# A change to a kernel

A Trainium2 kernel in raw Bass. Each change is traced through the code before it is run; then its result is given, and at the end why.

## The inputs

From the reference program:

~~~python
D_MODEL = 1024
BATCH = 1
SEQ = 512
DEPTH = 2
CHUNK = 64
Q_BLOCK = 128
EPS = 1e-6
NEG = -1e30
FOX_HEADS = 4
FOX_DIM = 64
DIFF_HEADS = 4
DIFF_QK = 64
DIFF_V = 2 * DIFF_QK
MLA_HEADS = 4
MLA_NOPE = 64
MLA_ROPE = 32
MLA_V = 64
MLA_Q_RANK = 256
MLA_KV_RANK = 128
ROPE_THETA = 10000.0
D_FF = 2816
CONV_W = 3
MIX_WIDTH = FOX_HEADS * FOX_DIM + DIFF_HEADS * DIFF_V + MLA_HEADS * MLA_V
IN_SIZES = (FOX_HEADS * FOX_DIM, FOX_HEADS * FOX_DIM, FOX_HEADS * FOX_DIM, FOX_HEADS,
            DIFF_HEADS * 2 * DIFF_QK, DIFF_HEADS * 2 * DIFF_QK, DIFF_HEADS * DIFF_V,
            MLA_Q_RANK, MLA_KV_RANK, MLA_ROPE)
IN_COLS = sum(IN_SIZES)
GRID_W = 64
CTX_LEN = 256
N_MIXERS = 4
F32 = jnp.float32
ML_HEADS = 4
ML_DK = 256
ML_DV = 512
ML_QK = ML_HEADS * ML_DK
ML_INNER = ML_HEADS * ML_DV
ML_CHUNK = 64
ML_SPLITS = (ML_QK, 2 * ML_QK, 2 * ML_QK + ML_INNER, 2 * ML_QK + 2 * ML_INNER, 2 * ML_QK + 3 * ML_INNER)
ML_PROJ = 2 * ML_QK + 3 * ML_INNER + 4 * ML_HEADS
def setup_inputs(seed=0):
    out = dict(first_inputs(seed))
    for name, value in second_inputs(seed + 1).items():
        if name != "x":
            out[name + "_2"] = value
    return out
def setup_inputs(seed=0):
    import zlib
    import numpy as np
    out = dict(_drawn_inputs(seed))
    spreads = {}
    factors = {'diff_norm_g': 3.795,
     'q_norm_g': 8.0,
     'kv_norm_g': 8.0,
     'ln2_g': 2.869,
     'conv_b': 2.844,
     'final_g': 2.731,
     'ada_b_2': 4.021,
     'norm_g_2': 8.0,
     'ml_head_g_2': 8.0,
     'at_q_g_2': 8.0,
     'at_k_g_2': 8.0,
     'at_sink_2': 8.0}
    for name, (base, spread) in spreads.items():
        noise = np.random.default_rng([zlib.crc32(name.encode()), seed]).standard_normal(out[name].shape)
        drawn = base * np.exp(spread * noise) if base else spread * noise
        out[name] = __import__('jax').numpy.asarray(drawn.astype(out[name].dtype))
    for name, factor in factors.items():
        out[name] = (out[name] * factor).astype(out[name].dtype)
    return out
~~~

## The kernel

This version passes the check below. Parts that the changes do not touch are left out, as marked.

~~~python
from contextlib import ExitStack
import math
import numpy as np
import concourse.bass as bass
from concourse import mybir
F32 = mybir.dt.float32
F32R = mybir.dt.float32r
ALU = mybir.AluOpType
ACT = mybir.ActivationFunctionType
AX_X = mybir.AxisListType.X
P = 128
D = 1024
# ... lines 13 to 125 left out
ASB, ATT, ATV, AKR, AKH, AKL, AQS, APT, AZ = 0, 4096, 5504, 7040, 8576, 10112, 11648, 15744, 20864
# ... lines 127 to 175 left out
def program(nc, wts, prm, tab1, tab3, xt, ct, cv, out, known):
# ... lines 177 to 196 left out
    with ExitStack() as ctx:
# ... lines 198 to 346 left out
        apt = arena[:, APT:APT + 5120].rearrange("p (a k h b) -> p a k h b", a=2, k=5, h=4)
# ... lines 348 to 375 left out
        before = {t: (order[i - 1] if i else None) for i, t in enumerate(order)}
# ... lines 377 to 412 left out
        def _(pe):
            sems = {"act": act_done, "dve": dve_done, "pool": pool_done}
            readers = {}
            def claim(banks, *reader):
                for b in banks:
                    if b in readers and readers[b] != reader:
                        pe.wait_ge(sems[readers[b][0]], at(*readers[b]))
                    readers[b] = reader
# ... lines 421 to 494 left out
            def stir(b, n, by=idn):
                if b in readers:
                    reader = readers.pop(b)
                    pe.wait_ge(sems[reader[0]], at(*reader))
                for _ in range(n):
                    nc.tensor.matmul(ps[:, b, 0:128], by, by, start=True, stop=True)
            def norm(tag):
# ... lines 502 to 507 left out
                claim([b], "act", "ln", tag)
                chain(ps[:, b, :w], [(ones[:], scratch(tag)[1][:, :w])], ("norm", tag))
            pe.wait_ge(pool_done, at("pool", "ones"))
            for l in range(DEPTH):
                if l == 0:
                    stir(6, 24, ones[:])
                def h_ready(k):
                    pe.wait_ge(dve_done, at("dve", "hl", ("ln1", l), k))
                for m in range(2):
                    claim([m], "dve", "cn", l, m)
# ... lines 518 to 520 left out
                claim([2], "dve", "cn", l, 2)
                claim([3], "dve", "kr", l)
# ... lines 523 to 527 left out
                def tile_part(x, n, b, k0, kn):
                    (u, _, _, v), = views((x, l, n))
                    if k0 == 0:
                        claim([b], "dve", x + "l", l, n)
                    product(ps[:, b, :], lat(slice(0, 128)), [(u, k0, kn, [r[:, k0:k0 + kn, :] for r in v])],
                            *([(x, l, n), ("used", u)] if k0 + kn == KT else []), start=k0 == 0, stop=k0 + kn == KT)
                def value_tile(j, t, b, k0=0, kn=KT):
                    us = views(("v", l, j))
                    if k0 == 0:
                        claim([b], "act", "v", l, j, t)
# ... lines 538 to 547 left out
                claim([4], "dve", "rsc", l)
# ... lines 549 to 556 left out
                def turn_out(k, b, *blocks):
                    claim([b], "dve", "ot", l, k, blocks[-1] // 3)
# ... lines 559 to 568 left out
                def out_part(part, m, b):
# ... lines 570 to 572 left out
                    claim([b], "dve", *name)
# ... lines 574 to 576 left out
                def fill1(s):
# ... lines 578 to 582 left out
                    if s in MV_STEPS:
# ... lines 584 to 587 left out
                        claim([6], "act", "mv", l, x)
# ... lines 589 to 594 left out
                    if s in MQ_STEPS:
# ... lines 596 to 601 left out
                        claim([b], "dve", "mq", l, r)
                        chain(ps[:, b, :], [(w[:, k, 128 * r:128 * r + 128], cn[:, k, :]) for k in range(2)],
                              ("mq", l, r), *([("used", n)] if r == 3 else []))
                    if s in MK_STEPS:
# ... lines 606 to 608 left out
                        claim([b], "act", "mk", l, h)
# ... lines 610 to 619 left out
                for s in range(nu + 4):
                    if s < nu:
# ... lines 622 to 636 left out
                        claim([s % 3], "dve", "sm", l, s)
# ... lines 638 to 645 left out
                    if u in TASK_NO:
# ... lines 647 to 652 left out
                        claim([3 + tb], *(("act",) if tb else ("dve",)), "pt", l, u)
# ... lines 654 to 658 left out
                    if u in TASK_NO:
# ... lines 660 to 666 left out
                        claim([5], "dve", "o", l, u)
# ... lines 668 to 683 left out
                for j in range(FT):
                    for i in range(2):
                        claim([up_bank(2 * j + i)], "dve", "conv", l, 2 * j + i)
# ... lines 687 to 692 left out
                for j in range(4):
                    b = 2 * (j % 2)
                    for i in range(2):
                        claim([b + i], "dve", "xd", l, 2 * j + i)
# ... lines 697 to 706 left out
            def claim_pair(p, *reader):
                claim([2 * p, 2 * p + 1], *reader)
# ... lines 709 to 712 left out
            for i in range(2):
                claim([2 * i, 2 * i + 1], "act", "mqk", 0, i)
# ... lines 715 to 720 left out
            claim([4, 5], "dve", "glf")
# ... lines 722 to 773 left out
            def values(h):
# ... lines 775 to 778 left out
                for x in range(4):
                    unit(us, x, outs, lambda t: claim([banks[t]], "act", "mv2", h, t))
# ... lines 781 to 851 left out
            def mixed_out(f, j, half, ready=None):
# ... lines 853 to 859 left out
                                     rows(side(i), lambda k, c=c: g_hs[f][:, k - 8 * f, c],
                                          lambda k, c=c: g_ls[:, k - 8 * f, c]), [(nm, f, m)]))
                def claimed(n):
                    m, b = 2 * j + n // 2, 2 * MO_PAIRS[f][(2 * j + n // 2) % 4]
                    claim([b + n % 2], "dve", ("xmc", "xml")[n % 2], f, m)
                if ready is None:
                    unit(us, half, outs, claimed)
                    return
                u, k0, kn, v = us[half]
                for i in range(kn):
                    ready(k0 + i)
                    part = [(u, k0 + i, 1, [r[:, i:i + 1, :] for r in v])]
                    for n, (dst, pairs, names_) in enumerate(outs):
                        end = i == kn - 1
                        product(dst, pairs, part, *(names_ if end else []),
                                *([("used", u)] if end and n == 3 else []), start=False, stop=end)
            for h in range(ML_H):
                if h:
                    project_qk(h, 0)
                    head_norm(h - 1)
                project_qk(h, 1)
                if h == 2:
                    pe.wait_ge(dve_done, at("dve", "gl", 7))
                    for j, half in MO_ORDER[0]:
                        mixed_out(0, j, half)
                values(h)
                scores(h)
                gate_tile(4 * h, 1, 2)
                weight_sums(h)
                gate_tile(4 * h + 1, 1, 2)
                weight_rows(h)
                gate_tile(4 * h + 2, 1, 2)
                gate_tile(4 * h + 3, 0, 3)
                head_rows(h)
            pe.wait_ge(dve_done, at("dve", "gl", 11))
            mixed_out(1, 0, 0)
            head_norm(3)
            mixed_out(1, 1, 0)
            mixed_out(1, 0, 1, lambda k: pe.wait_ge(dve_done, at("dve", "gl", k)))
            for j, half in MO_ORDER[1][3:6]:
                mixed_out(1, j, half)
            def last_mixed(nm, c, x, i, *more):
                us = [views(("mo", 1, 3, n))[0] for n in range(2)]
                b = 2 * MO_PAIRS[1][2 + i] + (nm == "xml")
                if x == 0:
                    claim([b], "dve", nm, 1, 6 + i)
                product(ps[:, b, 0:c.stop - c.start],
                        rows(side(i), lambda k: g_hs[1][:, k - 8, c], lambda k: g_ls[:, k - 8, c]), [us[x]],
                        *([(nm, 1, 6 + i)] if x else []), *([("used", us[x][0])] if i and nm == "xmc" else []),
                        start=x == 0, stop=x == 1)
            for x in range(2):
                for i in range(2):
                    last_mixed("xml", slice(TC, TA), x, i)
            last_mixed("xmc", slice(0, TC), 0, 0)
            last_mixed("xmc", slice(0, TC), 0, 1)
            last_mixed("xmc", slice(0, TC), 1, 0)
            norm(("mL", 1))
            last_mixed("xmc", slice(0, TC), 1, 1)
            stir(0, 8)
            def ha_ready(k):
                pe.wait_ge(dve_done, at("dve", "hl", ("mL", 1), k))
            for t in range(NT):
                claim([t], "act", "aq", 0, t)
            project(("aq", 0), [(ps[:, t, 0:256], lat_toks(t), [("aq", 0, t)]) for t in range(NT)], ha_ready)
            norm(("mC", 1))
            turns = [2, 3, 4, 5, 0, 1]
            for j in range(2):
                def ready_kv(x, j=j):
                    if j == 0 and x == 4:
                        for m in range(KT):
                            pe.wait_ge(dve_done, at("dve", "hl", ("mC", 1), m))
                    claim([4 * (1 - j) + x % 4], "act", "akv", j, turns[x])
                project(("akv", j), [(ps[:, 4 * (1 - j) + x % 4, 0:256], ctx_toks(t) if t < 2 else lat_toks(t - 2),
                                      [("akv", j, t)]) for x, t in enumerate(turns)], claims=ready_kv)
            def turn_keys(g, part, b):
                claim([b], "dve", "ktl", g, part)
                if part == 0:
                    pe.wait_ge(dve_done, at("dve", "kr2"))
                for x in range(2 if part else 4):
                    last = nc.tensor.transpose(ps[:, b, 128 * x:128 * x + 128],
                                               akr[:, 4 * part + x, 128 * (g // 2):128 * (g // 2) + 128], idn)
                last.then_inc(pe_done, tick("pe", ("kt", g, part)))
# ... lines 942 to 947 stand in the diff
                last.then_inc(pe_done, tick("pe", ("qt", g, t)))
            def gate_half(g, i, half, b):
                us = views(("az", g))
                if half == 0:
                    claim([b], "act", "az", 2 * g + i)
                names_ = [("az", 2 * g + i)] if half else []
                names_ += [("used", us[half][0])] if i else []
                product(ps[:, b, :], lat(side(i)), [us[half]], *names_, start=half == 0, stop=half == 1)
            gate_half(0, 0, 0, 6)
            gate_half(0, 0, 1, 6)
            turn_keys(0, 0, 0)
            turn_keys(0, 1, 1)
            for t in range(NT):
                turn_queries(0, t, 2 + t)
            gate_half(0, 1, 0, 7)
            gate_half(0, 1, 1, 7)
            def out_part(m, b, k0, *names_, start, stop):
                (u, first, kn, v), = views(("ao", m // 2, k0 // 4))
                o, n = k0 - first, 4 if k0 == 0 or (start and stop) else 2
                product(ps[:, b, :], lat(side(m % 2)), [(u, k0, n, [r[:, o:o + n, :] for r in v])],
                        *names_, *([("used", u)] if m % 2 and stop else []), start=start, stop=stop)
            def fill(s):
                g, r = divmod(s, 16)
                if g < AT_KV - 1:
                    n = g + 1
                    if r in AQ_STEPS:
                        t, us = AQ_STEPS.index(r), views(("aq", n))
                        claim([7], "act", "aq", n, t)
                        product(ps[:, 7, 0:256], lat_toks(t), us, ("aq", n, t),
                                *([("used", x[0]) for x in us] if t == NT - 1 else []))
                    if r == 5:
                        turn_keys(n, 0, 6)
                    if r == 9:
                        turn_keys(n, 1, 6)
                    if r in AZ_STEPS:
                        i, half = divmod(AZ_STEPS.index(r), 2)
                        gate_half(n, i, half, 7)
                    for t, b in QT_STEPS.get(r, []):
                        turn_queries(n, t, b)
                elif r in AO_STEPS:
                    m = AO_STEPS.index(r)
                    if m == 0:
                        pe.wait_ge(pool_done, at("pool", "aol", 3))
                    claim([7], "dve", "xa0", m)
                    out_part(m, 7, 0, ("xa0", m), start=True, stop=True)
            nu = AT_H * NT
            out_bank = [2, 3, 7, 0, 4, 5, 6, 1]
            def begin_out(m):
                claim([out_bank[m]], "dve", "xa", m)
                out_part(m, out_bank[m], 4, start=True, stop=False)
            for s in range(nu + 5):
                n = s // 4 - 2
                last_read = ("dve", "ag1", n) if s % 4 == 0 and n >= 0 else ("dve", "asm", s)
                if s < nu:
                    g, i, h = s // 16, s // 4 % 4, s % 4
                    ks, ke = max(0, i - 1), min(NT, i + 2)
                    b, nl = 2 * (s % 2), 128 * (ke - ks)
                    if s % 16 == 0:
                        pe.wait_ge(dve_done, at("dve", "ktl", g, 1))
                    if s % 4 == 0:
                        pe.wait_ge(dve_done, at("dve", "qtl", g, i))
                    claim([b, b + 1], *last_read)
                    q = aqs_t[:, g % 2, h // 2, h % 2, 128 * i:128 * i + 128]
                    for dst, first, w in ((ps[:, b, 512 - nl:512], TC + 128 * ks, nl), (ps[:, b + 1, 0:TC], 0, TC)):
                        nc.tensor.matmul(dst, q, akh[:, g % 2, first:first + w], start=True, stop=False)
                        last = nc.tensor.matmul(dst, q, akl[:, g % 2, first:first + w], start=False, stop=True)
                    last.then_inc(pe_done, tick("pe", ("as", s)))
                if s % 4 == 0 and n >= 0:
                    if s >= nu:
                        claim([1], *last_read)
                    pe.wait_ge(dve_done, at("dve", "ad", n))
                    for x in range(2):
                        last = nc.tensor.matmul(ps[:, 1, 256 + 128 * x:384 + 128 * x],
                                                arcb[:, n % 2, 128 * x:128 * x + 128], idn, start=True, stop=True)
# ... lines 1022 to 1029 stand in the diff
                    last.then_inc(pe_done, tick("pe", ("at", u)))
                if s >= 7 and s % 4 in (3, 0):
                    n = (s - 7) // 4
                    g, i = divmod(n, 4)
                    pairs = [(atv[:, t, 128 * (g // 2):128 * (g // 2) + 128],
                              apt[:, n % 2, k].rearrange("p h b -> p (h b)")) for k, t in enumerate(keys_of(i))]
                    if s % 4 == 3:
                        pe.wait_ge(act_done, at("act", "apt", 4 * n + 3))
                        pe.wait_ge(dve_done, at("dve", "apt", 4 * n + 2))
                        claim([6], "dve", "ag3", n)
                        chain(ps[:, 6, :], pairs[:2], ("apv0", n), stop=False)
                    else:
                        chain(ps[:, 6, :], pairs[2:], ("apv", n), start=False)
                if s < nu:
                    fill(s)
                else:
                    if s == nu:
# ... lines 1047 to 1052 stand in the diff
                    out_part(m, out_bank[m], 6, ("xa", m), start=False, stop=True)
                else:
                    claim([out_bank[m]], "dve", "xa", m)
                    out_part(m, out_bank[m], 4, ("xa", m), start=True, stop=True)
        @block.scalar
        def _(act):
            def split(key, part=slice(None)):
                for u in units_of[key][part]:
                    n, k0, kn, w, sn = units_w[u]
                    act.wait_ge(loaded(u), loads(u))
                    if sn >= SPLIT_SLOTS:
                        act.wait_ge(pe_done, at("pe", "used", unit_of_split[sn - SPLIT_SLOTS]))
                    nc.scalar.activation(wh[:, sn % SPLIT_SLOTS, :kn * w], raw(u)[:, :kn * w],
                                         ACT.Copy).then_inc(act_done, tick("act", ("hi", u)))
            def square(tag, m, key=None, scale=1.0):
                src, nt, w, _ = norms[tag]
                if key:
                    act.wait_ge(dve_done, at("dve", *key, m))
                prev = before[tag]
                if m == 0 and prev:
                    act.wait_ge(pe_done, at("pe", "norm", prev))
                if m in (1, 2) and prev:
                    act.wait_ge(dve_done, at("dve", *last_scaled(prev)))
                if m >= 3:
                    act.wait_ge(pool_done, at("pool", "acc", tag, m - 2))
                sq, acc, _ = scratch(tag)
                dst = acc[:, :w] if m == 0 else sq[:, m % 2, :w]
                nc.scalar.activation(dst, src[:, m, :], ACT.Square, scale=scale).then_inc(
                    act_done, tick("act", ("sq", tag, m)))
            def high(tag, dst, j=0, tiles=None):
                _, nt, w, _ = norms[tag]
                sq = scratch(tag)[0]
                for m in tiles or range(nt):
                    act.wait_ge(dve_done, at("dve", "ht", tag, m))
                    if tag[0] in ("mC", "mL"):
                        nc.scalar.activation(dst[:, m, :], sq[:, m % 2, :w], ACT.Identity,
                                             bias=modv[:, tag[1], m, j:j + 1]).then_inc(
                            act_done, tick("act", ("hh", tag, m)))
                    else:
                        nc.scalar.activation(dst[:, m, :], sq[:, m % 2, :w], ACT.Copy).then_inc(
                            act_done, tick("act", ("hh", tag, m)))
            def root(tag):
                _, nt, w, width = norms[tag]
                act.wait_ge(pe_done, at("pe", "norm", tag))
                if before[tag]:
                    act.wait_ge(dve_done, at("dve", *last_scaled(before[tag])))
                rs = scratch(tag)[2][:, :w]
                nc.scalar.activation(rs, ps[:, norm_bank(tag), :w], ACT.Ln,
                                     bias=col("eps2" if tag == ("mL", 0) else "eps"), scale=1.0 / width).then_inc(
                    act_done, tick("act", ("ln", tag)))
                act.wait_ge(act_done, now("act"))
                nc.scalar.activation(rs, rs, ACT.Exp, scale=-0.5).then_inc(
                    act_done, tick("act", ("rstd", tag)))
            def load_exp_ln():
                nc.scalar.preload_act_table_set("natural_log_exp_and_others")
            def high_x(tag, *tiles):
                for m in tiles:
                    if tag == ("ln1", 0):
                        act.wait_ge(x_loaded[m // 2], 16)
                    elif tag[0] == "ln1":
                        act.wait_ge(dve_done, at("dve", "xd", tag[1] - 1, m))
                    else:
                        act.wait_ge(dve_done, at("dve", "xo", tag[1], 2, m))
                        if m >= 6:
                            act.wait_ge(pe_done, at("pe", "xo", tag[1], 2, KT - 1))
                    nc.scalar.activation(hH[:, m, :], xL[:, m, :], ACT.Identity,
                                         scale=col(tag[0], 8 * tag[1] + m)).then_inc(
                        act_done, tick("act", ("hh", tag, m)))
            def square_x(*tiles):
                for m in tiles:
                    nc.scalar.activation(x_sq[:, m, :], xL[:, m, :], ACT.Square).then_inc(
                        act_done, tick("act", ("sq", ("ln1", 0), m)))
            act.dma_start(prmt[:, 0:HEAD], prm[:, 0:HEAD]).then_inc(prm_loaded, 16)
            load_exp_ln()
            for l in range(DEPTH):
                if l:
                    act.dma_start(arena[:, 0:TAB1], tab1).then_inc(tab1_loaded, 16)
                else:
                    act.wait_ge(prm_loaded, 16)
                    high_x(("ln1", l), 0, 1)
# ... lines 1133 to 1676 left out
            for s in range(nu + 3):
# ... lines 1678 to 1691 left out
                if 0 <= u < nu and u % 2:
# ... lines 1693 to 1696 left out
                    nc.scalar.activation(apt[:, n % 2, 0:k, u % 4, :],
                                         psf[:, 2048:2048 + 128 * k].rearrange("p (k b) -> p k b", k=k),
                                         ACT.Copy).then_inc(act_done, tick("act", ("apt", u)))
# ... lines 1700 to 1705 left out
            for m in range(KT):
                act.wait_ge(dve_done, at("dve", "xa", m))
# ... lines 1708 to 1710 left out
        def _(dve):
# ... lines 1712 to 2327 left out
            for s in range(nu + 5):
# ... lines 2329 to 2351 left out
                if 0 <= u < nu and u % 2 == 0:
# ... lines 2353 to 2356 left out
                    V.tensor_copy(apt[:, n % 2, 0:k, u % 4, :],
                                  psf[:, 2048:2048 + 128 * k].rearrange("p (k b) -> p k b", k=k)).then_inc(
                        dve_done, tick("dve", ("apt", u)))
# ... lines 2360 to 2378 left out
            for m in range(KT):
                dve.wait_ge(pe_done, at("pe", "xa", m))
                V.scalar_tensor_tensor(out=xL[:, m, :], in0=ps[:, [2, 3, 7, 0, 4, 5, 6, 1][m], :],
                                       scalar=modv[:, 1, 16 + m, 0:1], in1=xL[:, m, :], op0=ALU.mult,
                                       op1=ALU.add).then_inc(dve_done, tick("dve", ("xa", m)))
# ... lines 2384 to 2691 left out
~~~

## The check

Each version is built for the chip and then run in the instruction-level simulator with its race detector on. The run must end, and the outputs must be finite and agree with the reference within bounds. A version can fail by a data race, a semaphore race, a deadlock, NaN or inf, wrong values, a read of memory that it has not written, or a refusal by the build. The simulator fills memory that was never written with NaN and refuses most reads of bytes that still belong to an earlier tile. The race detector takes semaphore waits and drains, with what follows from them, as order. Queue order serves between TensorE's matmuls and transposes, except in the row-tile case below; on another engine it does not order a compute instruction's write after an earlier compute instruction's read, whatever the distance. It also counts as data races, when nothing orders them, two engines on one PSUM bank and 32-partition quadrant, reads included; two matmuls from different row tiles of one tiling mode into one bank and quadrant; and two Pool instructions in which different Q7 cores both read or both write the same 16 partitions, the cores being counted from each operand's start partition. A wait on an engine's compute instruction covers its earlier compute instructions. Most reads of SBUF or PSUM bytes last written under another tensor's name are refused, padding included.

## Change 1, to the kernel above

~~~diff
--- before.py
+++ after.py
@@ -942,6 +942,8 @@
             def turn_queries(g, t, b):
                 claim([b], "dve", "qtl", g, t)
                 if t == 0:
+                    if g:
+                        stir(b, 18)
                     pe.wait_ge(dve_done, at("dve", "qr", g))
                 for x in range(2):
                     last = nc.tensor.transpose(ps[:, b, 128 * x:128 * x + 128], atq[:, t, 128 * x:128 * x + 128], idn)
@@ -1022,8 +1024,10 @@
                     last.then_inc(pe_done, tick("pe", ("ar", n)))
                 u = s - 3
                 if 0 <= u < nu:
+                    claim([4, 5], *(("act",) if u % 2 else ("dve",)), "apt", u)
+                    if s % 16 in (14, 15):
+                        stir(4, 9)
                     pe.wait_ge(act_done, at("act", "aexp", u))
-                    claim([4, 5], *(("act",) if u % 2 else ("dve",)), "apt", u)
                     for j in range(len(keys_of(u // 4 % 4))):
                         last = nc.tensor.transpose(ps[:, 4 + j // 4, 128 * (j % 4):128 * (j % 4) + 128],
                                                    asb[:, u % 4, 128 * j:128 * j + 128], idn)
@@ -1047,6 +1051,8 @@
                         pe.wait_ge(pool_done, at("pool", "aol", 5))
                     for m in {nu: [0], nu + 1: [1, 2], nu + 2: [3], nu + 3: [4, 5]}.get(s, []):
                         begin_out(m)
+            claim([out_bank[6]], "dve", "xa", 6)
+            stir(out_bank[6], 20)
             pe.wait_ge(dve_done, at("dve", "aol", 6, 15))
             for m in range(KT):
                 if m < 6:
~~~

### Trace

1. Hunk by hunk.
 - `turn_queries` gains `stir(b, 18)` for t == 0 and g nonzero. It sits after `claim([b], "dve", "qtl", g, t)` and before the `qr` wait, and touches PSUM bank b, columns 0:128.
 - The softmax transposes for u = s - 3: the claim of banks 4 and 5 moves above the `aexp` wait, and `stir(4, 9)` is added when s % 16 is 14 or 15.
 - After the step loop, `claim([out_bank[6]], "dve", "xa", 6)` and `stir(out_bank[6], 20)` are added before the wait on `aol` 6. `out_bank` is [2, 3, 7, 0, 4, 5, 6, 1], so this is bank 6.

2. Operands of the added matmuls. `stir` issues `matmul(ps[:, b, 0:128], by, by, start=True, stop=True)` with `by=idn`. The output is 128 fp32 columns in one bank, and `idn` already serves as an operand of the kernel's transposes. The operands are legal and no new name is read.

3. What the two helpers do to `readers`. `claim` waits on the old reader when it differs from the new one, then stores `readers[b] = reader`. The new reader names the instruction that will read data not yet produced. `stir` tests `if b in readers`, runs `reader = readers.pop(b)` and then `pe.wait_ge(sems[reader[0]], at(*reader))`. It therefore waits for whichever reader is recorded, past or future. Does any call site rely on this order? The printed `stir(0, 8)` comes after the last mixed products have been issued, so any reader recorded for bank 0 there has its producer ahead of it on PE.

4. Hunk 2, by hand. The first trip is s = 14, u = 11, odd, so the claim stores ("act", "apt", 11) for banks 4 and 5. It waits for ("dve", "apt", 10), whose transposes went out at s = 13, so the claim itself is satisfiable. Moving it above the `aexp` wait takes no order away, since both waits still precede the transposes. `stir(4, 9)` then pops ("act", "apt", 11) and makes PE wait for that tick of `act_done`. The reader is the scalar copy of `psf[:, 2048:2048 + 128 * k]` into `apt`, which starts at 4 × 512 columns, bank 4. Its data are the transposes ticked ("at", 11), which PE issues only after the stir. The copy's wait is left out of the print, so this place rests on that one unseen line. At s = 15, u = 12, the same shape holds with the "dve" reader.

5. Hunk 1, same question. For g = 1, t = 0 the claim stores ("dve", "qtl", 1, 0), and `stir(b, 18)` pops it and waits for that DVE tick. The transposes ticked ("qt", 1, 0) come afterwards. The DVE side of `qtl` is left out, as is `QT_STEPS`, so the step at which this falls is not printed. It is reached through `fill(s)` with g = 0, somewhere in s = 0 to 15.

6. Hunk 3, where both sides are printed. The claim on bank 6 first waits for its previous recorded reader. It then stores ("dve", "xa", 6). `stir(6, 20)` pops this and issues `pe.wait_ge(dve_done, at("dve", "xa", 6))`. On DVE, the final loop runs `dve.wait_ge(pe_done, at("pe", "xa", m))` before each `scalar_tensor_tensor` ticked ("xa", m). For m = 0 the PE tick ("xa", 0) comes from `out_part(m, out_bank[m], 6, ("xa", m), start=False, stop=True)`, in the loop below the stir. PE waits for DVE's xa 6, while DVE waits for PE's xa 0. For m = 6, the PE tick comes from the `else` branch of that same later loop. Neither side can move.

7. Could another increment release that wait? `dve_done` gets one ordered tick per DVE instruction, and `at` names xa 6 itself. The DVE stream stops at xa 0, six instructions short of it. The PE queue cannot skip the wait to reach the `out_part` calls. Nothing printed breaks the cycle.

8. Could a race be met first? Each stir follows a claim that has waited for the earlier reader, and its own wait then stands in front of its matmuls. Those matmuls never issue, so they create no unordered PSUM access. The moved claim loses no wait either.

9. Weighing. The cycle in step 6 is closed by printed lines alone and holds on every schedule. The stirs of steps 4 and 5 have the same shape and are met earlier, within s = 0 to 15 of the attention loop. All three make PE wait for the consumer of data that it has not yet produced. The forecast is a deadlock, most likely already in the first 16 steps and at the latest before the final output products.

Verdict before the run: it deadlocks (chance of passing: 2 in 100).

### Result

The version deadlocked.

~~~text
DeadlockException: Deadlock detected!
simulate(): machine quiescent with 44 timeline(s) still parked — deadlock:
  core 0 I-13539: parked on SemWait { wait: SyncWait { sync_type: semaphore, id: 102, ant_name: Some("dve_done"), wait_mode: sem_ge_imm, wait_value: Some(1809), wait_reg: None }, receive_overhead_ns: 29 }
  core 0 I-18427: parked on SemWait { wait: SyncWait { sync_type: semaphore, id: 100, ant_name: Some("pe_done"), wait_mode: sem_ge_imm, wait_value: Some(958), wait_reg: None }, receive_overhead_ns: 8 }
[cut]
~~~

## Trying a fix

Steps 3 to 6 found this fault: the stir pops the reader just claimed. The park on `dve_done` >= 1809 fits step 5, likely `qtl`; the other is on `pe_done` >= 958. The message is cut. Each stir must precede its claim, so it waits for the old reader.

~~~diff
--- before.py
+++ after.py
@@ -941,8 +941,8 @@
                 last.then_inc(pe_done, tick("pe", ("kt", g, part)))
             def turn_queries(g, t, b):
+                if t == 0 and g:
+                    stir(b, 18)
                 claim([b], "dve", "qtl", g, t)
                 if t == 0:
-                    if g:
-                        stir(b, 18)
                     pe.wait_ge(dve_done, at("dve", "qr", g))
                 for x in range(2):
@@ -1025,7 +1025,7 @@
                 u = s - 3
                 if 0 <= u < nu:
-                    claim([4, 5], *(("act",) if u % 2 else ("dve",)), "apt", u)
                     if s % 16 in (14, 15):
                         stir(4, 9)
+                    claim([4, 5], *(("act",) if u % 2 else ("dve",)), "apt", u)
                     pe.wait_ge(act_done, at("act", "aexp", u))
                     for j in range(len(keys_of(u // 4 % 4))):
@@ -1052,5 +1052,4 @@
                     for m in {nu: [0], nu + 1: [1, 2], nu + 2: [3], nu + 3: [4, 5]}.get(s, []):
                         begin_out(m)
-            claim([out_bank[6]], "dve", "xa", 6)
             stir(out_bank[6], 20)
             pe.wait_ge(dve_done, at("dve", "aol", 6, 15))
~~~

Each stir now waits for the bank's earlier reader, the one the claim would have waited for, and the claim then records the new reader. The final bank 6 is claimed again in the output loop. Every matmul, wait on data and bank stays. The remaining risk is a bank in the unseen `QT_STEPS` holding an open sum, but the transposes would overwrite the same columns anyway. A pass is likely. Chance of passing: 92 in 100.

The patched version passed the check.

The run confirms that the three reordered places no longer deadlock, as tested together; none was tested alone, and the patched version was not run on a chip. The patch cures the fault and gives up no added matmul. That `qtl` is the parked wait was a guess at left-out lines, which the pass does not settle. The try's remark on an open sum argues from the overwritten columns only, while `start=True` clears the written-bits of the whole bank. Where a sum's bank is claimed as the sum is opened, such a sum would have stopped the version before the change too, since `claim` in `turn_queries` waits for the reader recorded there.

## Why change 1 failed

The deciding rule is in the code of the two helpers: `claim` records a reader still to come, and `stir` waits for whatever is recorded, so `stir` must not stand between a bank's claim and the work that the claimed reader consumes. Before the change, `claim` guarded these banks, by its wait for the earlier reader. A chip would hang as well, since the Trainium skill's page "Debugging Trainium Hangs" lists unsatisfiable semaphore waits as a cause; not run.

The trace in hindsight. The forecast was right. Step 3 decided it, by seeing that `stir` waits for whichever reader is recorded, even a future one; step 6 proved a cycle with both sides printed. Step 4 rested on the unseen wait of the scalar copy, and step 5 on the left-out DVE side of `qtl` and on `QT_STEPS`; both said so. The result settles that the version deadlocks, but not at which of the three stirs it stopped first.

To carry over. When warm-up matmuls are added through a helper that waits for a bank's recorded reader, check that it does not run between the claim that records a reader and the issue of the work which that reader consumes, because there the wait is for a consumer of work not yet issued.
